# A change to a kernel

A Trainium2 kernel in Tile. Each change is traced through the code before it is run; then its result is given, and at the end why.

## The inputs

From the reference program:

~~~python
D_MODEL = 2048
BATCH = 1
SEQ = 512
DEPTH = 1
DEC_BATCH = 8
DEC_SEQ = 1
PAST_LEN = 4096
PAGE_SIZE = 128
DN_HEADS = 8
DN_DK = 128
DN_DV = 128
DN_QK = DN_HEADS * DN_DK
DN_V = DN_HEADS * DN_DV
CONV_W = 4
CONV_CH = 2 * DN_QK + DN_V
CHUNK = 64
S5_CH = D_MODEL // 2
S5_GROUP = 16
S5_GROUPS = S5_CH // S5_GROUP
S5_STATE = 64
FFN_HIDDEN = -((-8 * D_MODEL) // (3 * 256)) * 256
IN_SIZES = (DN_QK, DN_QK, DN_V, DN_V, DN_HEADS, DN_HEADS, S5_CH, D_MODEL, D_MODEL)
IN_DIM = DN_QK + DN_QK + DN_V + DN_V + DN_HEADS + DN_HEADS + S5_CH + D_MODEL + D_MODEL
NORM_EPS = 1e-6
L2_EPS = 1e-6
kernel_name = "hybrid_gdn_s5_decoder_step"
_first_inputs = setup_inputs
_narrow_inputs = setup_inputs
~~~

The reference program's inputs, by name, type and shape:

~~~text
x_prompt: float32 [1, 512, 2048]
x_sample: float32 [8, 1, 2048]
state_dn_conv: float32 [1, 8, 3, 3072]
state_dn_ssm: float32 [1, 8, 8, 128, 128]
state_s5_re: float32 [1, 8, 64, 64]
state_s5_im: float32 [1, 8, 64, 64]
norm1: float32 [1, 2048]
w_in: float32 [1, 2048, 9232]
dn_conv_w: float32 [1, 4, 3072]
dn_a_log: float32 [1, 8]
dn_dt_bias: float32 [1, 8]
dn_norm_w: float32 [1, 128]
w_br_dn: float32 [1, 1024, 2048]
s5_lam_re: float32 [1, 64, 64]
s5_lam_im: float32 [1, 64, 64]
s5_log_dt: float32 [1, 64]
s5_b_re: float32 [1, 64, 64, 16]
s5_b_im: float32 [1, 64, 64, 16]
s5_c_re: float32 [1, 64, 16, 64]
s5_c_im: float32 [1, 64, 16, 64]
s5_d: float32 [1, 1024]
w_glu: float32 [1, 1024, 1024]
w_br_s5: float32 [1, 1024, 2048]
w_out: float32 [1, 2048, 2048]
norm2: float32 [1, 2048]
w_ffn_gate: float32 [1, 2048, 5632]
w_ffn_up: float32 [1, 2048, 5632]
w_ffn_down: float32 [1, 5632, 2048]
norm_f: float32 [2048]
~~~

## The kernel

This version passes the check below. Parts that the changes do not touch are left out, as marked.

~~~python
import math
from contextlib import ExitStack
import concourse.bass as bass
import concourse.tile as tile
from concourse import mybir
from concourse.masks import make_identity
from concourse._compat import with_exitstack
F32 = mybir.dt.float32
F32R = mybir.dt.float32r
AF = mybir.ActivationFunctionType
ALU = mybir.AluOpType
AX = mybir.AxisListType
PSUM = bass.MemoryType.PSUM
DRAM = bass.MemoryType.DRAM
P = 128
D = 2048
NTOK = 512
NB = 8
T = NTOK + NB
HF = T // 2
KD = D // P
FF = 5632
HEADS = 8
EPS = 1e-6
NEG = -150.0
HP = 400
C_Q, C_K, C_V, C_Z, C_BA, C_U, C_GD, C_GS = 0, 1024, 2048, 3072, 4096, 4112, 5136, 7184
# ... lines 28 to 37 left out
):
    nc = tc.nc
    V, G, A, PE = nc.vector, nc.gpsimd, nc.scalar, nc.tensor
    xp = x_prompt[0]
    xs = x_sample.rearrange("b l d -> (b l) d")
    w_in, w_br_dn, w_glu, w_br_s5, w_out = w_in[0], w_br_dn[0], w_glu[0], w_br_s5[0], w_out[0]
    w_ffn_gate, w_ffn_up, w_ffn_down = w_ffn_gate[0], w_ffn_up[0], w_ffn_down[0]
    cp = ctx.enter_context(tc.tile_pool(name="cp", bufs=1))
    wp = ctx.enter_context(tc.tile_pool(name="wp", bufs=2))
    dp = ctx.enter_context(tc.tile_pool(name="dp", bufs=1, space=DRAM))
    pm = ctx.enter_context(tc.tile_pool(name="pm", bufs=2, space=PSUM))
    ps_s, big_s, gp_s = (ctx.enter_context(ExitStack()) for _ in range(3))
    ps = ps_s.enter_context(tc.tile_pool(name="ps", bufs=2, space=PSUM))
    big = big_s.enter_context(tc.tile_pool(name="big", bufs=6))
    def slot(name):
        return big.tile([P, 8, T], F32R, tag="slot", name=name)
    def pmt(name="m", tag="m"):
        return pm.tile([P, 512], F32, tag=tag, name=name)
    def halves(ap):
        return ap.rearrange("p (a b) -> p a b", a=2)
    def lo_part(out, full, hi):
        V.tensor_tensor(out, full, hi.bitcast(F32), ALU.subtract)
    def weights(src, k0, nk, col):
        raw = wp.tile([P, 8, P], F32, tag="raw", name="raw", bufs=3)
        hi = wp.tile([P, 8, P], F32R, tag="whi", name="whi")
        lo = wp.tile([P, 8, P], F32R, tag="wlo", name="wlo")
        nc.sync.dma_start(
            raw[:, :nk], src[k0 * P:(k0 + nk) * P, col:col + P].rearrange("(k p) m -> p k m", p=P))
        A.activation(hi[:, :nk], raw[:, :nk], AF.Copy)
        lo_part(lo[:, :nk], raw[:, :nk], hi[:, :nk])
        return hi, lo
    def product(src, row0, col, xs_, name="pt"):
        pt = ps.tile([P, 2, 512], F32, tag="pt", name=name)
# ... lines 71 to 82 left out
    ident = cp.tile([P, P], F32, name="ident")
    make_identity(nc, ident)
    ones = cp.tile([P, P], F32, name="ones")
    G.memset(ones, 1.0)
    triu = cp.tile([P, P], F32, name="triu")
    G.affine_select(out=triu, in_=ones, pattern=[[1, P]], compare_op=ALU.is_ge, fill=0.0,
                    base=0, channel_multiplier=-1)
    mneg = cp.tile([P, 2, P], F32, name="mneg")
    G.memset(mneg, 0.0)
    G.affine_select(out=mneg[:, 0], in_=mneg[:, 0], pattern=[[1, P]], compare_op=ALU.is_gt,
                    fill=NEG, base=0, channel_multiplier=-1)
    G.affine_select(out=mneg[:, 1], in_=mneg[:, 1], pattern=[[1, P]], compare_op=ALU.is_ge,
                    fill=NEG, base=0, channel_multiplier=-1)
    neghalf = cp.tile([P, 16], F32, name="neghalf")
    G.memset(neghalf, -0.5)
    def rsqrt(t):
        n = t.shape[1]
        G.tensor_tensor(t, t, neghalf[0:t.shape[0], 0:n], ALU.pow)
    vecs = cp.tile([P, 2, P], F32, name="vecs")
# ... lines 102 to 107 left out
    def load_vectors():
        with tc.tile_pool(name="vr", bufs=1) as vr:
            rows = vr.tile([P, 2, P], F32, name="rows")
# ... lines 111 to 121 left out
    HT = []
# ... lines 123 to 126 left out
    with tc.tile_pool(name="x0", bufs=1) as x0:
        xt = [x0.tile([P, D], F32, name=f"x{c}") for c in range(5)]
        ss = x0.tile([P, 5, 2], F32, name="ss")
        junk = x0.tile([P, D // 2], F32, name="junk")
# ... lines 131 to 170 left out
        hd = x0.tile([P, KD, NB], F32, name="hd")
# ... lines 172 to 178 left out
    usc = [dp.tile([P, T], F32, name=f"usc{i}") for i in range(8)]
    ysc = [dp.tile([P, T], F32, name=f"ysc{i}") for i in range(8)]
    g5sc = [dp.tile([P, T], F32, name=f"g5sc{i}") for i in range(8)]
    gates = [[dp.tile([P, T], F32, name=f"gate{j}_{i}") for i in range(KD)] for j in range(2)]
    bb = cp.tile([P, 5, 8], F32, name="bb")
    gg = cp.tile([P, 5, 8], F32, name="gg")
    egc = cp.tile([P, 4, 8], F32, name="egc")
    negc = cp.tile([P, 4, 8], F32, name="negc")
    gcs = cp.tile([P, 4, 8], F32, name="gcs")
    egl = cp.tile([P, 4, 8], F32, name="egl")
    ekd = cp.tile([P, 4, 8], F32, name="ekd")
    decv = cp.tile([P, 2, 8, 8], F32, name="decv")
    def beta_decay():
        with tc.tile_pool(name="bap", bufs=1) as bp:
            bc = bp.tile([P, 2, 8], F32, name="bc")
# ... lines 194 to 197 left out
            bsb = bp.tile([16, T], F32, name="bsb")
# ... lines 199 to 203 left out
            tb = bp.tile([P, 5, 16], F32, name="tb")
# ... lines 205 to 208 left out
            xa = bp.tile([P, 5, 8], F32, name="xa")
            V.tensor_tensor(xa, tb[:, :, 8:16], bc[:, 1:2].to_broadcast([P, 5, 8]), ALU.add)
            e = bp.tile([P, 5, 8], F32, name="e")
            V.scalar_tensor_tensor(e, xa, -1.0, xa, op0=ALU.mult, op1=ALU.min)
            A.activation(e, e, AF.Exp)
            den = bp.tile([P, 5, 8], F32, name="den")
# ... lines 215 to 217 left out
            z2 = bp.tile([P, 5, 8], F32, name="z2")
            V.tensor_tensor(z2, e, e, ALU.mult)
            q = bp.tile([P, 5, 8], F32, name="q")
# ... lines 221 to 238 left out
            dv = bp.tile([8, 2, 8, 8], F32, name="dv")
            eg = bp.tile([8, 2, 8], F32, name="eg")
# ... lines 241 to 248 left out
    def s5_setup(pp, sp, s5m):
        rows = sp.tile([32, 3, P], F32, name="s5rows")
        dtc = sp.tile([32, 2], F32, name="dtc")
# ... lines 252 to 254 left out
        dk = sp.tile([32, 2], F32, name="dk")
        dq = sp.tile([32, 2], F32, name="dq")
        di = sp.tile([32, 2], mybir.dt.int32, name="di")
# ... lines 258 to 274 left out
        lam = sp.tile([P, 3, 32], F32, name="lam")
# ... lines 276 to 278 left out
        def tl(name):
            if name not in names:
                names[name] = sp.tile([P, 32], F32, name="s5" + name)
            return names[name]
        def tt(o, a, b, op):
            V.tensor_tensor(o, a, b, op)
            return o
        def ts(o, a, s1, op0, s2=None, op1=None):
            if s2 is None:
                V.tensor_scalar(o, a, s1, None, op0=op0)
            else:
                V.tensor_scalar(o, a, s1, s2, op0=op0, op1=op1)
            return o
        def stt(o, a, s, b, op0, op1):
            V.scalar_tensor_tensor(o, a, s, b, op0=op0, op1=op1)
            return o
        M, S, AD = ALU.mult, ALU.subtract, ALU.add
# ... lines 296 to 309 left out
        NA = 7
        def tla(name):
            return sp.tile([P, NA, 32], F32, tag="ang" + name, name="ang" + name)
# ... lines 313 to 333 left out
        t2, sn, cs = tla("kf"), tla("sn"), tla("cs")
# ... lines 335 to 342 left out
        sc = pp.tile([P, NA, 2, 32], F32, name="sc")
# ... lines 344 to 356 left out
        apow = pp.tile([P, 3, 2, 32], F32, name="apow")
        ai_n = pp.tile([P, 3, 32], F32, name="ai_n")
# ... lines 359 to 361 left out
        def square(ore, oim, re, im):
            tt(tmp, im, im, M)
            tt(oim, re, im, M)
            ts(oim, oim, 2.0, M)
            tt(ore, re, re, M)
            tt(ore, ore, tmp, S)
# ... lines 368 to 370 left out
        rho = pp.tile([P, 32], F32, name="rho")
# ... lines 372 to 390 left out
        bbar = pp.tile([P, 2, 32, 16], F32, name="bbar")
        cc = pp.tile([P, 2, 32, 16], F32, name="cc")
        braw = sp.tile([P, 2, 32, 16], F32, name="braw")
        t1 = sp.tile([P, 32, 16], F32, name="t1")
# ... lines 395 to 416 left out
    GB = 4
    NCK = NTOK // 8
    def cmul(eng, tp, out, inp, sre, sim, nim, n):
        t1 = tp.tile([P, 2, GB, 64], F32, tag="cma", name="cm1")[:, :, :, 0:n]
        t2 = tp.tile([P, 2, GB, 64], F32, tag="cmb", name="cm2")[:, :, :, 0:n]
        sh = [P, GB, n]
        eng.tensor_tensor(t1, inp, sre.unsqueeze(1).unsqueeze(3).to_broadcast([P, 2, GB, n]), ALU.mult)
        eng.tensor_tensor(t2[:, 0], inp[:, 1], nim.unsqueeze(2).to_broadcast(sh), ALU.mult)
        eng.tensor_tensor(t2[:, 1], inp[:, 0], sim.unsqueeze(2).to_broadcast(sh), ALU.mult)
        eng.tensor_tensor(out, t1, t2, ALU.add)
    def u_tile(i, upp):
        pt = product(w_in, 0, C_U + i * P, HT)
        us = gp.tile([P, T], F32, tag="gtile", name="us")
        A.activation(halves(us), pt[:, :, 0:HF], AF.Copy)
        up = upp[:, i]
        V.tensor_copy(up[:, 0:NTOK].rearrange("p (l n) -> p l n", l=8),
                      us[:, 0:NTOK].rearrange("p (n l) -> p l n", l=8))
        V.tensor_copy(up[:, NTOK:T], us[:, NTOK:T])
        nc.sync.dma_start(usc[i], up)
    def gate_tile(t):
        j, i = t // KD, t % KD
        pt = product(w_in, 0, (C_GD, C_GS)[j] + i * P, HT)
        gt = gp.tile([P, T], F32, tag="gate", name="gate")
        with tc.high_priority(offset=HP):
            A.activation(halves(gt), pt[:, :, 0:HF], AF.Sigmoid)
            nc.sync.dma_start(gates[j][i], gt)
    def s5_steps(upp):
        with ExitStack() as es:
            s5m = slot("s5m").bitcast(F32).rearrange("p a b -> p (a b)")
            sp = es.enter_context(tc.tile_pool(name="s5c", bufs=1))
            su_s = es.enter_context(ExitStack())
            su = su_s.enter_context(tc.tile_pool(name="s5u", bufs=1))
            apow, ai_n, rot, rho, bbar, cc = s5_setup(sp, su, s5m)
            x0 = sp.tile([P, 2, 2, 8, 16], F32, name="x0s")
            pfin = sp.tile([P, 2, 32], F32, name="pfin")
            sfin = sp.tile([P, 2, 2, 8, 16], F32, name="sfin")
            for i, src in enumerate((state_s5_re, state_s5_im)):
                xr = su.tile([P, 2, P], F32, name="xr", bufs=2)
# ... lines 455 to 462 left out
            s1 = es.enter_context(tc.tile_pool(name="s5w", bufs=1))
            s2 = es.enter_context(tc.tile_pool(name="s5x", bufs=2))
            tz = [s5m[:, j * 1024:(j + 1) * 1024].rearrange("p (g m) -> p g m", g=8) for j in range(2)]
            Q = s5m[:, 2048:3072].rearrange("p (r g l c) -> p r g l c", r=2, g=GB, l=8)
            uz = [s1.tile([P, 8, 80], F32, name=f"uz{j}") for j in range(2)]
            bd = s1.tile([P, 2, GB, 2, 16], F32, name="bd")
# ... lines 469 to 471 left out
            def tables(bt):
                gs = slice(bt * GB, (bt + 1) * GB)
                T_, U_ = tz[bt % 2], uz[bt % 2]
# ... lines 475 to 480 left out
                W = s1.tile([P, 2, GB, 9, 16], F32, name="W")
# ... lines 482 to 493 left out
                QT = s2.tile([P, GB, 2, P], F32, name="QT")
# ... lines 495 to 507 left out
                kd = s1.tile([32, GB, P], F32, name="kd")
# ... lines 509 to 514 left out
                E = s2.tile([P, 2, GB, NCK], F32, name="E")
                G.memset(E[:, 0, :, 0:1], 1.0)
                G.memset(E[:, 1, :, 0:1], 0.0)
                for i in range(6):
# ... lines 519 to 522 left out
                    t1 = s1.tile([P, 2, GB, 32], F32, name="et1")
                    t2 = s1.tile([P, 2, GB, 32], F32, name="et2")
# ... lines 525 to 529 left out
                WR = s2.tile([P, GB, 2, P], F32, name="WR")
# ... lines 531 to 535 left out
            def states(bt):
                gs = slice(bt * GB, (bt + 1) * GB)
                T_, U_ = tz[bt % 2], uz[bt % 2]
                QT, E = st[bt]["QT"], st[bt]["E"]
                rz = s1.tile([P, 2, GB, NCK], F32, name="rz")
# ... lines 541 to 544 left out
                bs = s1.tile([P, 2, GB, 72], F32, name="bs")
# ... lines 546 to 558 left out
                v1 = s1.tile([P, 2, GB, NCK], F32, name="v1")
                v2 = s1.tile([P, 2, GB, NCK], F32, name="v2")
# ... lines 561 to 575 left out
                X = s2.tile([P, GB, 2, 73], F32, name="X")
# ... lines 577 to 585 left out
                d1 = s1.tile([P, 2, GB, 8], F32, name="d1")
# ... lines 587 to 591 left out
            def outputs(bt):
                gs = slice(bt * GB, (bt + 1) * GB)
                T_, U_ = tz[bt % 2], uz[bt % 2]
                WR, X = st[bt]["WR"], st[bt]["X"]
                ys = s1.tile([P, 8, 72], F32, name="ys")
# ... lines 597 to 608 left out
            def finish(bt):
                yt = gp.tile([P, T], F32, tag="gtile", name="yt")
                nc.sync.dma_start(yt, ysc[bt])
                V.scalar_tensor_tensor(yt, upp[:, bt], dskip[:, bt:bt + 1], yt, op0=ALU.mult, op1=ALU.add)
                gt = gp.tile([P, T], F32, tag="gtile", name="gt")
                A.activation(gt[:, 0:NTOK].rearrange("p (n l) -> p l n", l=8),
                             yt[:, 0:NTOK].rearrange("p (l n) -> p l n", l=8), AF.Gelu_apprx_tanh)
                A.activation(gt[:, NTOK:T], yt[:, NTOK:T], AF.Gelu_apprx_tanh)
                nc.sync.dma_start(g5sc[bt], gt)
# ... lines 618 to 632 left out
            for r, (po, so) in enumerate(((p_s5_re, s_s5_re), (p_s5_im, s_s5_im))):
# ... lines 634 to 637 left out
                fs = gp.tile([P, T], F32, tag="gtile", name="fs")[:, 0:3 * P].rearrange("p (a m) -> p a m", a=3)
# ... lines 639 to 644 left out
    def decode(dec, dd, de, ohi, olo):
        q_, k_, v_, z_ = (dec[:, i].rearrange("p h b -> p (h b)") for i in range(4))
        def t64(name):
            return dd.tile([P, 64], F32, name=name)
        kqn = dd.tile([P, 2, 64], F32, name="kqn")
# ... lines 650 to 653 left out
        nr = dd.tile([P, 1], F32, name="nr")
# ... lines 655 to 663 left out
        for b in range(NB):
            st = de.tile([P, 8, P], F32, name="st", bufs=8)
# ... lines 666 to 678 left out
        be = decv[:, 1].rearrange("p h b -> p (h b)")
# ... lines 680 to 693 left out
        on = dd.tile([64, 1], F32, name="on")
# ... lines 695 to 704 left out
        vr = dd.tile([64, P], F32, name="vr")
        V.tensor_copy(vr, pvt[0:64, 0:P])
        vsc = dp.tile([8, 8, P], F32, name="vsc")
# ... lines 708 to 710 left out
        for b in range(NB):
            st = sts[b]
            vb = de.tile([P, 8, P], F32, name="vb")
# ... lines 714 to 719 left out
    def dn_steps(ohi, olo):
        with ExitStack() as es:
            d1 = es.enter_context(tc.tile_pool(name="d1", bufs=1))
            nc.sync.dma_start(s_dn_conv[0, :, 0:2, :], state_dn_conv[0, :, 1:3, :])
            hsum = d1.tile([P, 24, 8], F32, name="hsum")
            with tc.tile_pool(name="dh", bufs=1) as dh:
                hr = dh.tile([24, 3072], F32, name="hr")
                nc.sync.dma_start(hr, state_dn_conv[0].rearrange("b i c -> (b i) c"))
                ht = dh.tile([P, 24, 8, 3], F32, name="ht")
# ... lines 729 to 734 left out
                h2 = dh.tile([P, 24, 8], F32, name="h2")
# ... lines 736 to 740 left out
            u0 = d1.tile([P, 4, 32], F32, name="u0")
            with tc.tile_pool(name="dg", bufs=1) as dg:
                u0g = dg.tile([16, 32, 32], F32, name="u0g")
# ... lines 744 to 748 left out
            ub = [d1.tile([P, 4, P], F32, name=f"ub{j}") for j in range(2)]
            l64 = [d1.tile([64, 4, 64], F32, name=f"l64{j}") for j in range(2)]
            for t in ub + l64:
                G.memset(t, 0.0)
            xdsc = [dp.tile([4, 4, 32, 32], F32, name=f"xdsc{j}") for j in range(2)]
            uisc = [dp.tile([4, 4, 32, 32], F32, name=f"uisc{j}") for j in range(2)]
            dec = d1.tile([P, 4, 8, 8], F32, name="dec")
            d2s = es.enter_context(ExitStack())
            d2 = d2s.enter_context(tc.tile_pool(name="d2", bufs=2))
            hd = {}
            def conv_tile(h, s):
                c0, ti = ((C_K, 8), (C_Q, 0), (C_V, 16))[s]
                t = ti + h
                if s == 0:
                    hd[h] = dict(kq=d2.tile([P, 2, T], F32, name="kq", bufs=3), tail=d2.tile([P, 3, 11], F32, name="tail"))
                if s == 2:
                    hd[h]["vv"] = d2.tile([P, T], F32, name="vv", bufs=3)
                dst = hd[h]["vv"] if s == 2 else hd[h]["kq"][:, s]
                pt = product(w_in, 0, c0 + h * P, HT)
                pre = d2.tile([P, 3 + T], F32, name="pre")
                G.memset(pre[:, 0:3], 0.0)
                A.activation(halves(pre[:, 3:3 + T]), pt[:, :, 0:HF], AF.Copy)
                yc = d2.tile([P, T], F32, name="yc", bufs=1)
# ... lines 772 to 780 left out
            def z_tile(h):
                pt = product(w_in, 0, C_Z + h * P, HT)
                zs = d2.tile([P, T], F32, name="zs")
                A.activation(halves(zs), pt[:, :, 0:HF], AF.Silu)
                G.tensor_copy(dec[:, 3, h], zs[:, NTOK:T])
                hd[h]["zs"] = zs
            def conv_state(h):
                pcr = pmt("pcr", "e")
                for s in range(3):
                    PE.transpose(pcr[0:11, s * P:(s + 1) * P], hd[h]["tail"][:, s], ident)
                crow = gp.tile([P, T], F32, tag="gtile", name="crow")[0:11, 0:3 * P].rearrange("p (s c) -> p s c", s=3)
                V.tensor_copy(crow.rearrange("p s c -> p (s c)"), pcr[0:11, 0:384])
                for s, ti in enumerate((8, 0, 16)):
                    c = (ti + h) * P
                    nc.sync.dma_start(p_dn_conv[0, 0, :, c:c + P], crow[0:3, s])
                    nc.sync.dma_start(s_dn_conv[0, :, 2, c:c + P], crow[3:11, s])
            def prep(h):
                kq = hd[h]["kq"]
                sq = d2.tile([P, 2, NTOK], F32, tag="g4", name="sq")
# ... lines 800 to 805 left out
                sse = d2.tile([P, 8], F32, name="sse")
                V.tensor_scalar(sse, pss[:, 0:8], EPS, None, op0=ALU.add)
                rkq = d2.tile([P, 8], F32, name="rkq")
                V.tensor_copy(rkq, sse)
                rsqrt(rkq)
                irk = d2.tile([P, 4], F32, name="irk")
                V.tensor_tensor(irk, sse[:, 0:4], rkq[:, 0:4], ALU.mult)
                dj = d2.tile([P, 4], F32, name="dj")
                V.tensor_tensor(dj, rkq[:, 0:4], rkq[:, 0:4], ALU.mult)
                V.tensor_tensor(dj, dj, bb[:, 0:4, h], ALU.mult)
                kdc = d2.tile([P, 4], F32, name="kdc")
                V.tensor_tensor(kdc, dj, ekd[:, :, h], ALU.mult)
                gam = d2.tile([P, 4, 2, P], F32, tag="g4", name="gam")
# ... lines 819 to 825 left out
                xpm = d2.tile([P, 4, 2, P], F32, name="xpm")
# ... lines 827 to 834 left out
                xm = gp.tile([P, T], F32, tag="gtile", name="xm")[:, 0:NTOK].rearrange("p (c i) -> p c i", c=4)
# ... lines 836 to 840 left out
                dx = d2.tile([P, 32, 32], F32, tag="g4", name="dx")
                nc.sync.dma_start(dx.rearrange("p j i -> p (j i)"),
                                    xds.rearrange("c b j i -> (c b) (j i)").unsqueeze(0).to_broadcast([8, 16, 1024]))
                uu = d2.tile([P, 4, 32], F32, name="uu")
                G.tensor_copy(uu, u0)
                tm = d2.tile([P, 4, 32], F32, name="tm", bufs=1)
# ... lines 847 to 857 left out
            def invert(h):
# ... lines 859 to 864 left out
                uc = d2.tile([P, 4, 32], F32, name="uc", bufs=1)
# ... lines 866 to 868 left out
                lc = d2.tile([P, 4, 32], F32, name="lc", bufs=1)
# ... lines 870 to 873 left out
                zt = d2.tile([P, 4, 32], F32, name="zt", bufs=1)
# ... lines 875 to 893 left out
                zt2 = d2.tile([P, 4, 64], F32, name="zt2", bufs=1)
# ... lines 895 to 903 left out
                kdt = d2.tile([P, 4, P], F32, name="kdt", bufs=1)
                vt = d2.tile([P, 4, P], F32, name="vt", bufs=1)
# ... lines 906 to 914 left out
            def chunk(h, cs):
                kq = hd[h]["kq"]
                xpm = hd[h]["xpm"]
                U = hd[h]["U"]
                kdt = hd[h]["kdt"]
                vt = hd[h]["vt"]
                if cs[0] == 0:
                    hd[h]["ot"] = d2.tile([P, 4, P], F32, name="ot", bufs=1)
                    S = None
                else:
                    S = hd[h]["S"]
                ot = hd[h]["ot"]
                for c in cs:
                    tsl = slice(c * P, (c + 1) * P)
                    pa = pmt("pa")
                    if c:
                        PE.matmul(pa[:, 0:P], kq[:, 0, tsl], S, start=True, stop=True)
                        PE.matmul(pa[:, P:2 * P], kq[:, 1, tsl], S, start=True, stop=True)
                        r = d2.tile([P, P], F32, name="r")
                        V.scalar_tensor_tensor(r, pa[:, 0:P], negc[:, c, h:h + 1], vt[:, c],
                                               op0=ALU.mult, op1=ALU.add)
                        o1 = d2.tile([P, P], F32, name="o1")
# ... lines 937 to 941 left out
                    w = d2.tile([P, P], F32, name="w")
# ... lines 943 to 945 left out
                    Sn = d2.tile([P, P], F32, name="S")
# ... lines 947 to 952 left out
                    S = Sn
                hd[h]["S"] = S
            def output(h):
                S = hd[h]["S"]
# ... lines 957 to 960 left out
                oss = d2.tile([P, 4], F32, name="oss")
                osq = d2.tile([P, P], F32, name="osq")
                for c in range(4):
                    A.activation(osq, ot[:, c], AF.Square, accum_out=oss[:, c:c + 1])
                rq = d2.tile([P, 4], F32, name="rq")
# ... lines 966 to 975 left out
                of = gp.tile([P, T], F32, tag="gtile", name="of")[:, 0:NTOK]
# ... lines 977 to 999 left out
            with tc.tile_pool(name="dd", bufs=1) as dd, tc.tile_pool(name="de", bufs=2) as de, \
                    tc.tile_pool(name="dt", bufs=4) as dt:
                yield dt
                yield from decode(dec, dd, de, ohi, olo)
    gp = gp_s.enter_context(tc.tile_pool(name="gp", bufs=2))
# ... lines 1005 to 1018 left out
    for _ in s5:
# ... lines 1020 to 1031 left out
    OT = [(ohi[:, k], olo[:, k]) for k in range(8)]
# ... lines 1033 to 1035 left out
    for k in range(8):
        gf = gl.tile([P, T], F32, tag="gtile", name="gf")
# ... lines 1038 to 1041 left out
    for i in range(8):
        pt = product(w_glu, 0, i * P, G5)
        sg = gl.tile([P, T], F32, tag="gtile", name="sg")
        A.activation(halves(sg), pt[:, :, 0:HF], AF.Sigmoid)
        gf = gl.tile([P, T], F32, tag="gtile", name="gf")
# ... lines 1047 to 1051 left out
    GT = [(ghi[:, k], glo[:, k]) for k in range(8)]
    def s5_part(t, out, gl):
        gs = gl.tile([P, T], F32, tag="gtile", name="gs")
        nc.sync.dma_start(gs, gates[1][t])
        pt = product(w_br_s5, 0, t * P, GT)
        V.tensor_tensor(halves(out), pt[:, :, 0:HF], halves(gs), ALU.mult)
    m2 = slot("m2").bitcast(F32)
    for t in range(8):
        s5_part(t, m2[:, t], gl)
        next(dn, None)
    for _ in dn:
        pass
    gp_s.close()
    acc_ = [slot("acc0").bitcast(F32), slot("acc1").bitcast(F32)]
    def acc(t):
        return acc_[t // 8][:, t % 8]
    fin = big_s.enter_context(tc.tile_pool(name="fin", bufs=1))
    rstd2 = fin.tile([P, T], F32, name="rstd2")
    asc = [dp.tile([P, T], F32, name=f"asc{t}") for t in range(KD)]
    def squares(pool):
        ssq = pool.tile([P, T], F32, name="ssq", bufs=1)
        sqt = pool.tile([P, T], F32, name="sqt", bufs=1)
        def add(t, x):
            if t == 0:
                A.activation(ssq, x, AF.Square)
            else:
                A.activation(sqt, x, AF.Square)
                (V if t == KD - 1 else G).tensor_tensor(ssq, ssq, sqt, ALU.add)
        def rstd():
            pr = pmt("pr")
            for c in range(4):
                PE.matmul(pr[:, c:c + 1], ssq[:, c * P:(c + 1) * P], ones[:, 0:1], start=True, stop=True)
            PE.matmul(pr[0:NB, 4:5], ssq[:, NTOK:T], ones[:, 0:1], start=True, stop=True)
            rt = cp.tile([P, 5], F32, name="rt")
            G.memset(rt, 1.0)
            V.tensor_scalar(rt[:, 0:4], pr[:, 0:4], 1.0 / D, EPS, op0=ALU.mult, op1=ALU.add)
            V.tensor_scalar(rt[0:NB, 4:5], pr[0:NB, 4:5], 1.0 / D, EPS, op0=ALU.mult, op1=ALU.add)
            rsqrt(rt)
            return rt
        return add, rstd
    XS = {}
    NAMES = ("B11", "B21", "T2", "T1", "T3", "T4", "B22")
    XS["T3"] = fin.tile([P, 8, T], F32R, name="xt3")
    def parts(x, q):
        return x[:, q, 0:HF], x[:, q, HF:T]
    def put(name, q, src, scale=None):
        hi, lo = parts(XS[name], q)
        if scale is None:
            A.activation(hi, src, AF.Copy)
            lo_part(lo, src, hi)
        else:
            A.activation(hi, src, AF.Copy, scale=scale)
            V.scalar_tensor_tensor(lo, src, scale, hi.bitcast(F32), op0=ALU.mult, op1=ALU.subtract)
    with tc.tile_pool(name="xdp", bufs=1) as xdp:
        xdt = fin.tile([P, KD, NB], F32, name="xdt")
        xd = xdp.tile([NB, D], F32, name="xd")
# ... lines 1108 to 1112 left out
    with tc.tile_pool(name="mp", bufs=8) as mp, tc.tile_pool(name="mq", bufs=2) as mq:
        add_squares, rstd = squares(mq)
        for m in range(2):
            MT = []
            for i in range(8):
                t = m * 8 + i
                gd = mq.tile([P, T], F32, name="gd")
# ... lines 1120 to 1122 left out
                else:
                    gs = mq.tile([P, T], F32, name="gs")
# ... lines 1125 to 1128 left out
                mhi = mp.tile([P, T], F32R, name="mhi")
                mlo = mp.tile([P, T], F32R, name="mlo")
# ... lines 1131 to 1136 left out
            for t in range(KD):
                a = acc(t)
                if m == 0:
                    xt = mq.tile([P, 4, P], F32, name="xt")
# ... lines 1141 to 1153 left out
                if t < 8:
                    A.activation(a, a, AF.Copy, scale=sc)
                    put("B11", t, a[:, 0:HF])
                    t1 = mq.tile([P, HF], F32, name="t1", bufs=1)
                    G.tensor_tensor(t1, a[:, HF:T], a[:, 0:HF], ALU.subtract)
                    put("T1", t, t1)
                else:
                    q = t - 8
                    b = acc(q)
                    t3 = mq.tile([P, HF], F32, name="t3")
                    t2 = mq.tile([P, HF], F32, name="t2")
                    put("B21", q, a[:, 0:HF], sc)
                    V.scalar_tensor_tensor(t3, a[:, HF:T], sc, b[:, HF:T], op0=ALU.mult, op1=ALU.subtract)
                    G.tensor_tensor(t2, t3, b[:, 0:HF], ALU.add)
                    put("T2", q, t2)
                    put("T3", q, t3)
                    V.scalar_tensor_tensor(b[:, 0:HF], a[:, 0:HF], sc, t2, op0=ALU.mult, op1=ALU.subtract)
                    A.activation(b[:, HF:T], a[:, HF:T], AF.Copy, scale=sc)
        rt = rstd()
    ps_s.close()
    px_ = ctx.enter_context(tc.tile_pool(name="px", bufs=1, space=PSUM))
    def bank(tag, bufs=1):
        return px_.tile([P, 512], F32, tag=tag, name="p" + tag, bufs=bufs)[:, 0:HF]
    pair = []
    def split_tiles(kp):
        if pair:
            hi, lo = pair.pop()
            return hi[:, 4:4 + kp], lo[:, 4:4 + kp]
        hi = wp.tile([P, 8, P], F32R, tag="whi", name="whi")
        lo = wp.tile([P, 8, P], F32R, tag="wlo", name="wlo")
        if kp <= 4:
            pair.append((hi, lo))
        return hi[:, 0:kp], lo[:, 0:kp]
    def strassen(A_, kp, X, sp, rep):
        def comb(a, b, op):
            t = sp.tile([P, (kp + 3) // 4 * 4, P], F32, tag="s", name="s")[:, 0:kp]
            G.tensor_tensor(t, a, b, op)
            return t
        def prod(o, w, name, start=True):
            hi, lo = split_tiles(kp)
            A.activation(hi, w, AF.Copy)
            lo_part(lo, w, hi)
            for q in range(kp):
                xhi, xlo = X(name, q)
                for i, (w_, x_) in enumerate(((hi, xhi), (hi, xlo), (lo, xhi))):
                    PE.matmul(o, w_[:, q], x_, start=start and q == 0 and i == 0, stop=q == kp - 1 and i == 2,
                              skip_group_check=not start)
        x = bank("x", 2)
        prod(x, A_[0][0], "B11")
        rep("p1", x)
        yield
        z = bank("z")
        prod(z, A_[0][1], "B21")
        rep("11", z)
        s1 = comb(A_[1][0], A_[1][1], ALU.add)
        s2 = comb(s1, A_[0][0], ALU.subtract)
        prod(x, s2, "T2", start=False)
        rep("u2", x)
        y = bank("y")
        prod(y, s1, "T1")
        s4 = comb(A_[0][1], s2, ALU.subtract)
        s3 = comb(A_[0][0], A_[1][0], ALU.subtract)
        prod(x, s3, "T3", start=False)
        rep("u3", x)
        rep("22", y)
        yield
        prod(x, A_[1][1], "T4", start=False)
        rep("21", x)
        prod(y, s4, "B22", start=False)
        rep("12", y)
    def run(streams):
        last = None
        for g in streams:
            next(g)
            if last:
                next(last, None)
            next(g)
            last = g
        next(last, None)
    def block(src, k0, nk, col, pool):
        raw = pool.tile([P, 8, P], F32, tag="raw", name="raw", bufs=3 if pool is wp else None)
        nc.sync.dma_start(
            raw[:, 0:nk], src[k0 * P:(k0 + nk) * P, col:col + P].rearrange("(k p) m -> p k m", p=P))
        return raw
    NP = FF // (2 * P)
    hsc = [dp.tile([P, 4, HF], F32, name=f"hsc{i}") for i in range(NP)]
    r2 = halves(rstd2)
    with tc.tile_pool(name="rw", bufs=4) as rw, tc.tile_pool(name="sp", bufs=4) as sp, \
            tc.tile_pool(name="fp", bufs=2) as fp:
# ... lines 1243 to 1246 left out
        b22 = [fp.tile([P, 4, HF], F32, tag="hu", name="b22") for _ in range(2)]
        for j in range(2):
            A.activation(b22[j], acc_[0][:, 4 * j:4 * j + 4, HF:T], AF.Copy)
        XS["B22"] = slot("xB22")
        for q in range(8):
            put("B22", q, b22[q // 4][:, q % 4])
        sgate = [None]
        first = [True]
        def rstd_rows():
            prb = [pmt("prb0"), pmt("prb1")]
            for c in range(4):
                PE.matmul(prb[0][:, c * P:(c + 1) * P], rt[:, c:c + 1].to_broadcast([P, P]), ident, start=True, stop=True)
            PE.matmul(prb[1][:, 0:NB], rt[0:NB, 4:5].to_broadcast([NB, P]), ident[0:NB, 0:NB], start=True, stop=True)
            V.tensor_copy(rstd2[:, 0:NTOK], prb[0])
            V.tensor_copy(rstd2[:, NTOK:T], prb[1][:, 0:NB])
        def up_or_gate(i, up):
            src = w_ffn_up if up else w_ffn_gate
            A_ = [[block(src, 8 * j, 8, (2 * i + n) * P, rw if n else wp) for j in range(2)] for n in range(2)]
            c = fp.tile([P, 4, HF], F32, tag="hu" if up else "hg", name="hu" if up else "hg")
            tmp = {}
            def rep(step, o):
                if step in ("p1", "u2", "u3"):
                    tmp[step] = fp.tile([P, HF], F32, name=step, bufs=1)
                    A.activation(tmp[step], o, AF.Copy)
                    return
                j = (int(step[0]) - 1) * 2 + int(step[1]) - 1
                d = c[:, j]
                if step == "21":
                    if up:
                        V.tensor_tensor(d, o, sgate[0][:, j], ALU.mult)
                    else:
                        V.tensor_tensor(d, o, r2[:, 0], ALU.mult)
                    return
                V.tensor_tensor(d, o, tmp[{"11": "p1", "12": "u2", "22": "u3"}[step]], ALU.add)
                if not up:
                    G.tensor_tensor(d, d, r2[:, j % 2], ALU.mult)
                else:
                    G.tensor_tensor(d, d, sgate[0][:, j], ALU.mult)
                if step == "12":
                    if up:
                        nc.sync.dma_start(hsc[i], c)
                    else:
                        A.activation(c, c, AF.Silu)
                        for n in range(2):
                            G.tensor_tensor(c[:, 2 * n:2 * n + 2], c[:, 2 * n:2 * n + 2], r2, ALU.mult)
                        sgate[0] = c
            g = strassen(A_, 8, lambda name, q: parts(XS[name], q), sp, rep)
            yield next(g)
            if first[0]:
                rstd_rows()
                first[0] = False
            yield next(g)
            next(g, None)
        run(up_or_gate(i, up) for i in range(NP) for up in range(2))
    big_s.close()
    CHUNKS = (3, 4, 4, 4, 4, 3)
    with tc.tile_pool(name="hs", bufs=12) as hs, tc.tile_pool(name="cf", bufs=1) as cf, \
            tc.tile_pool(name="ac", bufs=1) as ac, tc.tile_pool(name="rw2", bufs=2) as rw2, \
            tc.tile_pool(name="sp2", bufs=4) as sp2, tc.tile_pool(name="f2", bufs=1) as f2:
        accs = [ac.tile([P, 4, HF], F32, name=f"ac{i}") for i in range(8)]
        add_squares, rstd = squares(f2)
        def half(name):
            return hs.tile([P, 4, 2, HF], F32R, tag="hs", name=name)
        def prepare(q0, kp):
            X = {n: half("x" + n) for n in NAMES[:5]}
            late = cf.tile([P, 2, 4, HF], F32, name="late")
            def put2(name, q, src):
                hi, lo = X[name][:, q, 0], X[name][:, q, 1]
                A.activation(hi, src, AF.Copy)
                lo_part(lo, src, hi)
            for q in range(kp):
                f = cf.tile([P, 6, HF], F32, name="f", bufs=2)
                nc.sync.dma_start(f[:, 0:3], hsc[q0 + q][:, 0:3])
                nc.sync.dma_start(late[:, 1, q], hsc[q0 + q][:, 3])
                b11, b12, b21, t1, t3, t2 = (f[:, i] for i in range(6))
                b22 = late[:, 1, q]
                G.tensor_tensor(t1, b12, b11, ALU.subtract)
                G.tensor_tensor(t3, b22, b12, ALU.subtract)
                G.tensor_tensor(t2, t3, b11, ALU.add)
                G.tensor_tensor(late[:, 0, q], b21, t2, ALU.subtract)
                for name, src in (("B11", b11), ("B21", b21), ("T2", t2), ("T1", t1), ("T3", t3)):
                    put2(name, q, src)
                yield X
            for i, name in enumerate(("T4", "B22")):
                X[name] = half("x" + name)
                for q in range(kp):
                    put2(name, q, late[:, i, q])
            yield X
        def down(q0, kp, i, X, first, last):
            A_ = []
            for n in range(2):
                raw = block(w_ffn_down, 2 * q0, 2 * kp, (2 * i + n) * P, rw2 if n else wp)
                v = raw[:, 0:2 * kp].rearrange("p (q h) m -> p h q m", h=2)
                A_.append([v[:, 0], v[:, 1]])
            a = accs[i]
            if first:
                for n in range(2):
                    nc.sync.dma_start(a[:, 2 * n:2 * n + 2].rearrange("p a b -> p (a b)"), asc[2 * i + n])
            def rep(step, o):
                j = {"p1": 0, "u2": 1, "u3": 3}.get(step)
                if j is None:
                    j = (int(step[0]) - 1) * 2 + int(step[1]) - 1
                V.tensor_tensor(a[:, j], o, a[:, j], ALU.add)
            yield from strassen(A_, kp, lambda name, q: (X[name][:, q, 0], X[name][:, q, 1]), sp2, rep)
            if last:
                for n in range(2):
                    finish(2 * i + n, a[:, 2 * n:2 * n + 2].rearrange("p a b -> p (a b)"))
        yt = []
        def finish(t, a):
            if t == 0:
                yt.extend(half(f"yt{c}").bitcast(F32).rearrange("p a b c -> p (a b c)")[:, 0:D] for c in range(5))
            add_squares(t, a)
            A.activation(a, a, AF.Copy, scale=nf[:, t:t + 1])
            py = pmt("pyt")
            for c in range(4):
                PE.transpose(py[:, c * P:(c + 1) * P], a[:, c * P:(c + 1) * P], ident)
            for c in range(4):
                if c % 2:
                    V.tensor_copy(yt[c][:, t * P:(t + 1) * P], py[:, c * P:(c + 1) * P])
                else:
                    A.activation(yt[c][:, t * P:(t + 1) * P], py[:, c * P:(c + 1) * P], AF.Copy)
            pyd = pmt("pyd", "e")
            PE.transpose(pyd[0:NB, 0:P], a[:, NTOK:T], ident)
            A.activation(yt[4][0:NB, t * P:(t + 1) * P], pyd[0:NB, 0:P], AF.Copy)
        def streams():
            q0 = 0
            nxt = prepare(0, CHUNKS[0])
            for c, kp in enumerate(CHUNKS):
                X = None
# ... lines 1376 to 1395 left out
_INS = ['x_prompt', 'x_sample', 'state_dn_conv', 'state_dn_ssm', 'state_s5_re', 'state_s5_im',
# ... lines 1397 to 1399 left out
_OUTS = [((1, 512, 2048), 'float32'), ((8, 1, 2048), 'float32'),
# ... lines 1401 to 1404 left out
def kernel(**inputs):
# ... lines 1406 to 1412 left out
    for name in _INS:
        a = _np.ascontiguousarray(inputs[name])
        arrays[f"in_{name}_dram"] = a
        args.append(nc.dram_tensor(f"in_{name}_dram", a.shape, _mybir.dt.from_np(a.dtype), kind="ExternalInput").ap())
    for i, (shape, dtype) in enumerate(_OUTS):
        dt = _mybir.dt.from_np(_np.dtype(dtype))
        args.append(nc.dram_tensor(f"out_{i}_dram", shape, dt, kind="ExternalOutput").ap())
# ... lines 1420 to 1424 left out
~~~

## The check

Each version is built for the chip and then run in the instruction-level simulator with its race detector on. The run must end, and the outputs must be finite and agree with the reference within bounds. A version can fail by a data race, a semaphore race, a deadlock, NaN or inf, wrong values, a read of memory that it has not written, or a refusal by the build. The simulator fills memory that was never written with NaN and refuses most reads of bytes that still belong to an earlier tile. Tile gives a tile its slot at its first write; tiles of one tag take their slots in the order in which the code first writes them, while other ready work may be reordered; a deadlock over slots is found when the kernel is built.

## Change 1, to the kernel above

~~~diff
--- before.py
+++ after.py
@@ -43,12 +43,13 @@
     w_in, w_br_dn, w_glu, w_br_s5, w_out = w_in[0], w_br_dn[0], w_glu[0], w_br_s5[0], w_out[0]
     w_ffn_gate, w_ffn_up, w_ffn_down = w_ffn_gate[0], w_ffn_up[0], w_ffn_down[0]
     cp = ctx.enter_context(tc.tile_pool(name="cp", bufs=1))
-    wp = ctx.enter_context(tc.tile_pool(name="wp", bufs=2))
+    wp_s = ctx.enter_context(ExitStack())
+    wp = wp_s.enter_context(tc.tile_pool(name="wp", bufs=2, side="right"))
     dp = ctx.enter_context(tc.tile_pool(name="dp", bufs=1, space=DRAM))
     pm = ctx.enter_context(tc.tile_pool(name="pm", bufs=2, space=PSUM))
-    ps_s, big_s, gp_s = (ctx.enter_context(ExitStack()) for _ in range(3))
+    ps_s, gp_s = (ctx.enter_context(ExitStack()) for _ in range(2))
     ps = ps_s.enter_context(tc.tile_pool(name="ps", bufs=2, space=PSUM))
-    big = big_s.enter_context(tc.tile_pool(name="big", bufs=6))
+    big = ctx.enter_context(tc.tile_pool(name="big", bufs=6))
     def slot(name):
         return big.tile([P, 8, T], F32R, tag="slot", name=name)
     def pmt(name="m", tag="m"):
@@ -1065,12 +1066,13 @@
     acc_ = [slot("acc0").bitcast(F32), slot("acc1").bitcast(F32)]
     def acc(t):
         return acc_[t // 8][:, t % 8]
-    fin = big_s.enter_context(tc.tile_pool(name="fin", bufs=1))
+    x3 = ctx.enter_context(tc.tile_pool(name="x3", bufs=1))
+    fin_s = ctx.enter_context(ExitStack())
+    fin = fin_s.enter_context(tc.tile_pool(name="fin", bufs=1))
     rstd2 = fin.tile([P, T], F32, name="rstd2")
     asc = [dp.tile([P, T], F32, name=f"asc{t}") for t in range(KD)]
-    def squares(pool):
-        ssq = pool.tile([P, T], F32, name="ssq", bufs=1)
-        sqt = pool.tile([P, T], F32, name="sqt", bufs=1)
+    def squares(pool, at=None):
+        ssq, sqt = at or [pool.tile([P, T], F32, name=n, bufs=1) for n in ("ssq", "sqt")]
         def add(t, x):
             if t == 0:
                 A.activation(ssq, x, AF.Square)
@@ -1091,7 +1093,7 @@
         return add, rstd
     XS = {}
     NAMES = ("B11", "B21", "T2", "T1", "T3", "T4", "B22")
-    XS["T3"] = fin.tile([P, 8, T], F32R, name="xt3")
+    XS["T3"] = x3.tile([P, 8, T], F32R, tag="x3", name="xt3")
     def parts(x, q):
         return x[:, q, 0:HF], x[:, q, HF:T]
     def put(name, q, src, scale=None):
@@ -1174,23 +1176,13 @@
     px_ = ctx.enter_context(tc.tile_pool(name="px", bufs=1, space=PSUM))
     def bank(tag, bufs=1):
         return px_.tile([P, 512], F32, tag=tag, name="p" + tag, bufs=bufs)[:, 0:HF]
-    pair = []
-    def split_tiles(kp):
-        if pair:
-            hi, lo = pair.pop()
-            return hi[:, 4:4 + kp], lo[:, 4:4 + kp]
-        hi = wp.tile([P, 8, P], F32R, tag="whi", name="whi")
-        lo = wp.tile([P, 8, P], F32R, tag="wlo", name="wlo")
-        if kp <= 4:
-            pair.append((hi, lo))
-        return hi[:, 0:kp], lo[:, 0:kp]
-    def strassen(A_, kp, X, sp, rep):
+    def strassen(A_, kp, X, parts_of, sp, rep):
         def comb(a, b, op):
             t = sp.tile([P, (kp + 3) // 4 * 4, P], F32, tag="s", name="s")[:, 0:kp]
             G.tensor_tensor(t, a, b, op)
             return t
         def prod(o, w, name, start=True):
-            hi, lo = split_tiles(kp)
+            hi, lo = parts_of()
             A.activation(hi, w, AF.Copy)
             lo_part(lo, w, hi)
             for q in range(kp):
@@ -1252,6 +1244,8 @@
             put("B22", q, b22[q // 4][:, q % 4])
         sgate = [None]
         first = [True]
+        def wparts():
+            return [wp.tile([P, 8, P], F32R, tag=t, name=t) for t in ("whi", "wlo")]
         def rstd_rows():
             prb = [pmt("prb0"), pmt("prb1")]
             for c in range(4):
@@ -1290,7 +1284,7 @@
                         for n in range(2):
                             G.tensor_tensor(c[:, 2 * n:2 * n + 2], c[:, 2 * n:2 * n + 2], r2, ALU.mult)
                         sgate[0] = c
-            g = strassen(A_, 8, lambda name, q: parts(XS[name], q), sp, rep)
+            g = strassen(A_, 8, lambda name, q: parts(XS[name], q), wparts, sp, rep)
             yield next(g)
             if first[0]:
                 rstd_rows()
@@ -1298,45 +1292,71 @@
             yield next(g)
             next(g, None)
         run(up_or_gate(i, up) for i in range(NP) for up in range(2))
-    big_s.close()
+    fin_s.close()
+    wp_s.close()
     CHUNKS = (3, 4, 4, 4, 4, 3)
-    with tc.tile_pool(name="hs", bufs=12) as hs, tc.tile_pool(name="cf", bufs=1) as cf, \
-            tc.tile_pool(name="ac", bufs=1) as ac, tc.tile_pool(name="rw2", bufs=2) as rw2, \
-            tc.tile_pool(name="sp2", bufs=4) as sp2, tc.tile_pool(name="f2", bufs=1) as f2:
-        accs = [ac.tile([P, 4, HF], F32, name=f"ac{i}") for i in range(8)]
-        add_squares, rstd = squares(f2)
+    HW = 8 * HF
+    with tc.tile_pool(name="hs", bufs=9) as hs, tc.tile_pool(name="sp2", bufs=4) as sp2, \
+            tc.tile_pool(name="cl", bufs=1) as cl:
+        def flat(ap):
+            return ap.rearrange("p a b -> p (a b)")
+        def quad(ap):
+            return ap.rearrange("p (a b) -> p a b", a=4)
+        raw_c = flat(slot("raws").bitcast(F32))
+        wx = [flat(slot("wx0")), flat(slot("wx1")), flat(x3.tile([P, 8, T], F32R, tag="x3", name="wx2"))]
+        fl = flat(slot("fl").bitcast(F32))
+        acs = [flat(slot(f"ac{i}").bitcast(F32)) for i in range(2)]
+        accs = [quad(acs[i // 4][:, i % 4 * 4 * HF:(i % 4 + 1) * 4 * HF]) for i in range(8)]
+        f_ = [fl[:, i * 6 * HF:(i + 1) * 6 * HF].rearrange("p (a b) -> p a b", a=6) for i in range(2)]
+        late = [quad(fl[:, 12 * HF:16 * HF]), cl.tile([P, 4, HF], F32, name="late")]
+        wslots = [[quad(w[:, HW + i * 512:HW + (i + 1) * 512]) for w in wx[0:2]] for i in range(4)]
+        wslots += [[quad(wx[2][:, HW + (2 * i + j) * 512:HW + (2 * i + j + 1) * 512]) for j in range(2)] for i in range(2)]
+        turn_ = {"f": 0, "raw": 0, "w": 0, "h": 0}
+        def nth(kind, n):
+            i = turn_[kind]
+            turn_[kind] = (i + 1) % n
+            return i
+        def w_slots(kp):
+            return [v[:, 0:kp] for v in wslots[nth("w", 6)]]
         def half(name):
+            i = nth("h", 12)
+            if i < 3:
+                return wx[i][:, 0:HW].rearrange("p (a b c) -> p a b c", a=4, b=2)
             return hs.tile([P, 4, 2, HF], F32R, tag="hs", name=name)
+        ssq = [flat(f_[i][:, 0:2]) for i in range(2)]
+        add_squares, rstd = squares(None, ssq)
         def prepare(q0, kp):
             X = {n: half("x" + n) for n in NAMES[:5]}
-            late = cf.tile([P, 2, 4, HF], F32, name="late")
             def put2(name, q, src):
                 hi, lo = X[name][:, q, 0], X[name][:, q, 1]
                 A.activation(hi, src, AF.Copy)
                 lo_part(lo, src, hi)
             for q in range(kp):
-                f = cf.tile([P, 6, HF], F32, name="f", bufs=2)
+                f = f_[nth("f", 2)]
                 nc.sync.dma_start(f[:, 0:3], hsc[q0 + q][:, 0:3])
-                nc.sync.dma_start(late[:, 1, q], hsc[q0 + q][:, 3])
+                nc.sync.dma_start(late[1][:, q], hsc[q0 + q][:, 3])
                 b11, b12, b21, t1, t3, t2 = (f[:, i] for i in range(6))
-                b22 = late[:, 1, q]
+                b22 = late[1][:, q]
                 G.tensor_tensor(t1, b12, b11, ALU.subtract)
                 G.tensor_tensor(t3, b22, b12, ALU.subtract)
                 G.tensor_tensor(t2, t3, b11, ALU.add)
-                G.tensor_tensor(late[:, 0, q], b21, t2, ALU.subtract)
+                G.tensor_tensor(late[0][:, q], b21, t2, ALU.subtract)
                 for name, src in (("B11", b11), ("B21", b21), ("T2", t2), ("T1", t1), ("T3", t3)):
                     put2(name, q, src)
                 yield X
             for i, name in enumerate(("T4", "B22")):
                 X[name] = half("x" + name)
                 for q in range(kp):
-                    put2(name, q, late[:, i, q])
+                    put2(name, q, late[i][:, q])
             yield X
         def down(q0, kp, i, X, first, last):
             A_ = []
             for n in range(2):
-                raw = block(w_ffn_down, 2 * q0, 2 * kp, (2 * i + n) * P, rw2 if n else wp)
-                v = raw[:, 0:2 * kp].rearrange("p (q h) m -> p h q m", h=2)
+                r = nth("raw", 4)
+                raw = raw_c[:, r * 1024:r * 1024 + 2 * kp * P].rearrange("p (k m) -> p k m", m=P)
+                nc.sync.dma_start(raw, w_ffn_down[2 * q0 * P:2 * (q0 + kp) * P, (2 * i + n) * P:(2 * i + n + 1) * P]
+                                  .rearrange("(k p) m -> p k m", p=P))
+                v = raw.rearrange("p (q h) m -> p h q m", h=2)
                 A_.append([v[:, 0], v[:, 1]])
             a = accs[i]
             if first:
@@ -1347,14 +1367,15 @@
                 if j is None:
                     j = (int(step[0]) - 1) * 2 + int(step[1]) - 1
                 V.tensor_tensor(a[:, j], o, a[:, j], ALU.add)
-            yield from strassen(A_, kp, lambda name, q: (X[name][:, q, 0], X[name][:, q, 1]), sp2, rep)
+            yield from strassen(A_, kp, lambda name, q: (X[name][:, q, 0], X[name][:, q, 1]), lambda: w_slots(kp), sp2, rep)
             if last:
                 for n in range(2):
                     finish(2 * i + n, a[:, 2 * n:2 * n + 2].rearrange("p a b -> p (a b)"))
         yt = []
         def finish(t, a):
             if t == 0:
-                yt.extend(half(f"yt{c}").bitcast(F32).rearrange("p a b c -> p (a b c)")[:, 0:D] for c in range(5))
+                yt.extend(hs.tile([P, 4, 2, HF], F32R, tag="hs", name=f"yt{c}").bitcast(F32)
+                          .rearrange("p a b c -> p (a b c)")[:, 0:D] for c in range(5))
             add_squares(t, a)
             A.activation(a, a, AF.Copy, scale=nf[:, t:t + 1])
             py = pmt("pyt")
~~~

### Trace

1. Hunks in order.
 - `wp` moves to `side="right"` under `wp_s`. `big` moves from `big_s` to `ctx`.
 - New pool `x3` holds `xt3`. `fin` goes under `fin_s`, and `squares` accepts ready views through `at`.
 - `split_tiles`/`pair` are removed. `strassen` takes `parts_of`, and gate/up pass `wparts`.
 - `fin_s.close()` and `wp_s.close()` replace `big_s.close()`.
 - Down stage: pools `cf`, `ac`, `rw2` and `f2` go, and `hs` drops from 12 to 9 buffers. Six `slot` tiles, one `x3` tile and `cl` are carved by hand for raw weights, weight parts, three halves, `f`, `late`, accumulators and square sums.
 - `prepare`, `down` and `finish` index these views. PSUM banks are untouched.

2. Do the carvings stay in bounds? A slot is 8*520 = 4160 elements, or 16640 bytes.
 - `HW` = 2080. `wslots` 0..3 in `wx0`/`wx1` end at 2080+2048 = 4128. In `wx2` the last start is 2080+3*512 = 3616, ending at 4128.
 - `fl`: `f_[0]` is 0..1560, `f_[1]` is 1560..3120, and `late[0]` is 3120..4160.
 - `accs[3]` ends at 16*260 = 4160. `raw_c` has four pieces of 1024, ending at 4096, and kp=4 needs 2*4*128 = 1024.
 - No two live views overlap except `ssq` on `f_`. Bounds close.

3. Are there enough slots? New `slot` tiles are raws, wx0, wx1, fl, ac0 and ac1, which is six of `bufs=6`.
 - Their predecessors are the gate/up operands, last read by the final up stream. `run(...)` is fully traced before any of the new tiles.
 - `wx2` follows `xt3` in `x3` the same way. No gate/up instruction needs a down-stage tile, so no cycle forms.

4. Space in the down stage, per partition.
 - Before: wp 3*4096+4*4096 = 28672; hs 12*8320 = 99840; cf 8320+12480 = 20800; ac 33280; rw2 8192; sp2 4*2048 = 8192; f2 4160. Sum 203136.
 - After: big 99840; x3 16640; hs 9*8320 = 74880; sp2 8192; cl 4160. Sum 203712. Growth is 576 bytes.
 - Visible `cp`: ident, ones and triu 1536, mneg 1024, neghalf 64, vecs 1024, bb and gg 320, the five [4,8] tiles 640, decv 512, rt about 32. That is about 5152, giving 208864 against about 208 KiB (about 212,800).
 - About 4,000 bytes remain for `cp` tiles in omitted lines, so the total cannot be finished. Nothing printed exceeds it.
 - The gate/up sum does not grow, since `xt3` only changes pool.

5. Pool nesting. On the left the order is cp, big, x3, fin, and `fin_s.close()` comes after rw, sp and fp leave. The printed lines show only `wp` on the right.
 - No printed line uses `wp` after `wp_s.close()`: `down` no longer calls `block`. `rstd2` is used only in gate/up.
 - The down pools reach into the old `wp` bytes, and ordering there rests on the pool release, as for other reused space.

6. Raw rotation. Stream g takes pieces 0,1, g+1 takes 2,3, and g+2 takes 0,1.
 - `run` does `next(g)`, `next(last, None)`, `next(g)`, so g's third part is traced during g+1's trip, before g+2 loads. Closed.

7. Weight parts. `nth("w", 6)` is called inside `prod`, which writes hi and lo and then reads both in its own matmuls. With 7 products per stream the index wraps, e.g. 0..5,0.
 - Each rewrite is traced after the earlier matmuls of that view, so the tracked WAR orders it. All writers use F32R views and `lo_part` reads hi as F32, as before.

8. Halves. A rewrite of a pool tile may be traced before the old tile's last read, because it waits for release. A rewrite of a `wx` view may not. Is the trace order right?
 - Chunk c takes numbers 7c..7c+6, modulo 12. Numbers 0..2 mod 12 are `wx`.
 - c=0: B11,B21,T2 in wx0..2. c=1: numbers 7..13, T4 and B22 in wx0,wx1. c=2: B11 (14) in wx2. c=3: 21..27, T1 (24), T3 (25), T4 (26) in wx0,1,2. c=4: 28..34, none. c=5: 35..41, B21 (36), T2 (37), T1 (38) in wx0,1,2.
 - Every reuse is at distance 12. The nine `hs` tiles rotate over the other nine numbers, the same distance as the old twelve.

9. The tight places.
 - Chunk 1's T4/B22 overwrite chunk 0's B11/B21. Those are read in parts one and two of each stream, so for the last stream they are traced before `run` fetches the next stream. Finishing `prepare(1)` at the start of chunk 1 is safe, but finishing it inside chunk 0's loop would be wrong.
 - Chunk 3's T1/T3 overwrite chunk 1's T4/B22. The last stream of chunk 1 reads those in part three, traced after the first `next` of chunk 2's first stream. `prepare(3)` must first be stepped after chunk 2's first yield. Chunk 5's T1 on chunk 3's T4 is alike.
 - The stepping lies in the left-out part of `streams`. The printed lines show `nxt = prepare(0, CHUNKS[0])`, `X = None` and a final yield after T4/B22. They fit draining at chunk start and stepping between streams, but do not prove it. No printed line shows a fault.

10. `f` and `late`. `f_` alternates and each view is consumed in its own trip. `late[0]` and `late[1]` are rewritten by the next `prepare`. The old single-buffer `late` already needed the former `prepare` to finish before its successor could write.
 - `ssq` on `f_[0]`/`f_[1]` columns 0..519: the first write is in `finish(0)`, after the last chunk's first stream has used `X["T4"]`. That key exists only after all `f` reads of the last `prepare` are traced. Closed.
 - At t=0 `A.activation(ssq, x, AF.Square)` writes all of it, and `sqt` is written at t=1 before its read.

11. `yt`. The old numbers 42..46 are 6..10 mod 12, all in `hs`. The direct `hs.tile` gives the same rotation. Rows written and read do not change.

12. Unwritten reads. `accs[i]` is filled by two DMAs when `first`. `late[1][:, q]` is loaded for q<kp. Weight views are cut to kp and halves are read for q<kp. All are written first.

13. Weighing. Bounds, slots, rotation and types close. The riskiest access is chunk 3's T1/T3 written by hand into wx0/wx1 over chunk 1's T4/B22; `run`'s `next(last, None)` closes it provided `prepare` is stepped between streams. The secondary risks are the `cp` total (build refusal) and wrong values from an early step. The forecast is that the version should pass.

Verdict before the run: it passes the check (chance of passing: 75 in 100).

### Result

The version passed the check.

## Why change 1 passed

A near version deadlocked:

~~~text
DeadlockException: Deadlock detected!
Tile ac0_28636 (needed by I-28920, InstDMACopy from kernel.py::1363) is waiting for a slot of tag 'slot' of pool 'big' (bufs=6); all of that tag's slots are held by ac0_28634, ac0_28635, fl_28633, raws_28629, wx0_28630, wx1_28631.
Tile xB21_29672 (needed by I-29684, InstActivation from kernel.py::1331) is waiting for a slot of tag 'hs' of pool 'hs' (bufs=9); all of that tag's slots are held by xB11_28782, xB21_28783, xB22_28700, xT1_28643, xT1_28785, xT2_28784, xT3_28644, xT3_28786, xT4_28693.
[cut]
~~~

From that version to this one:

~~~diff
--- before.py
+++ after.py
@@ -1306,5 +1306,6 @@
         wx = [flat(slot("wx0")), flat(slot("wx1")), flat(x3.tile([P, 8, T], F32R, tag="x3", name="wx2"))]
         fl = flat(slot("fl").bitcast(F32))
-        accs = [quad(flat(slot(f"ac{i}").bitcast(F32))[:, j * 4 * HF:(j + 1) * 4 * HF]) for i in range(2) for j in range(4)]
+        acs = [flat(slot(f"ac{i}").bitcast(F32)) for i in range(2)]
+        accs = [quad(acs[i // 4][:, i % 4 * 4 * HF:(i % 4 + 1) * 4 * HF]) for i in range(8)]
         f_ = [fl[:, i * 6 * HF:(i + 1) * 6 * HF].rearrange("p (a b) -> p a b", a=6) for i in range(2)]
         late = [quad(fl[:, 12 * HF:16 * HF]), cl.tile([P, 4, HF], F32, name="late")]
~~~

The easiest place to break is the slot count of tag "slot" in `big` (`bufs=6`). The down stage takes `raws`, `wx0`, `wx1` and `fl`, which leaves two slots for the accumulators. `acs = [flat(slot(f"ac{i}").bitcast(F32)) for i in range(2)]` takes exactly two, and `accs` only cuts four views from each.

The near version called `slot(...)` inside `for i in range(2) for j in range(4)`. That made eight accumulator tiles, twelve tiles in all for six slots. The message shows this: `ac0_28634` and `ac0_28635` hold the last two slots, and `ac0_28636`, the tile behind the third accumulator, waits at a DMA, likely the `asc` load under `if first`.

`accs[0]` is updated in every chunk and last read in `finish` in the last one, while the third accumulator must be loaded in chunk 0, so no slot comes free. The wait on `xB21_29672` in `hs` is likely a consequence, since chunk 0's streams cannot finish and release their halves.

The deciding rule is that each `slot()` call is a separate tile with its own slot, held until its last access. It comes from the code and the message. The `wx` halves rewritten by hand also came out right in the simulator; the stepping that orders them is in the partly left-out `streams`.

The trace in hindsight. The forecast was right. Step 3 decided it: "New `slot` tiles are raws, wx0, wx1, fl, ac0 and ac1, which is six of `bufs=6`", the count the near version broke. Recounted and equal: 203136 and 203712 bytes, growth 576, about 4,000 left for unseen `cp` tiles, and the half numbers modulo 12. Steps 4 and 9 rested on left-out lines. The pass settles that the pools fit and, for the simulator, that `streams` steps `prepare` late enough for chunk 3's T1/T3. Step 13 ranked that access riskiest and did not name the slot count. Step 5 left the reuse of the old `wp` bytes to the pool release; the race detector found nothing there, and a chip run was not run.

To carry over. When separate tiles are replaced by views carved from a few large tiles of one tag, count how often the allocating call runs, comprehensions included, and compare the tiles live together with `bufs`.
